# A change to a kernel

A Trainium2 kernel in Tile for eight cores. Each change is traced through the code before it is run; then its result is given, and at the end why.

## The inputs

From the reference program:

~~~python
D_MODEL = 1024
BATCH = 1
SEQ = 256
DEPTH = 2
EPS = 1e-6
SB_HEADS = 8
SB_HEAD_DIM = D_MODEL // 16
SB_WIDTH = SB_HEADS * SB_HEAD_DIM
SB_BLOCK = 128
GLA_HEADS = 4
GLA_DV = D_MODEL // 8
GLA_DK = GLA_DV // 2
GLA_KW = GLA_HEADS * GLA_DK
GLA_VW = GLA_HEADS * GLA_DV
GLA_GATE_RANK = 16
GLA_GATE_NORM = 16.0
GLA_CHUNK = 64
AB_SPLITS = [SB_WIDTH, 2 * SB_WIDTH, 3 * SB_WIDTH,
             3 * SB_WIDTH + GLA_KW, 3 * SB_WIDTH + 2 * GLA_KW,
             3 * SB_WIDTH + 2 * GLA_KW + GLA_VW,
             3 * SB_WIDTH + 2 * GLA_KW + 2 * GLA_VW]
AB_IN = 3 * SB_WIDTH + 2 * GLA_KW + 2 * GLA_VW + GLA_GATE_RANK
AB_MIX = SB_WIDTH + GLA_VW
SGU_WIDTH = 2 * D_MODEL
SGU_GROUPS = 8
SGU_GROUP_DIM = SGU_WIDTH // SGU_GROUPS
SGU_CHUNK = 128
PEER_HEADS = 8
PEER_TOPK = 16
N_KEYS = 128
N_EXPERTS = N_KEYS * N_KEYS
PEER_QDIM = 256
PEER_QHALF = PEER_QDIM // 2
PEER_TOKEN_BLOCK = 128
kernel_name = "hybrid_sb_gla_sgu_peer"
_drawn_inputs = setup_float32
def setup_float32(seed: int = 0) -> dict:
    key = jax.random.key(0)
    ks = jax.random.split(key, 20)
    n_even = (DEPTH + 1) // 2
    n_odd = DEPTH // 2
    nrm = jax.random.normal
    f32 = jnp.float32
    return {
        "x": nrm(ks[0], (BATCH, SEQ, D_MODEL), f32),
        "norm_mix": 1.0 + 0.02 * nrm(ks[1], (DEPTH, D_MODEL), f32),
        "norm_ffn": 1.0 + 0.02 * nrm(ks[2], (DEPTH, D_MODEL), f32),
        "ab_w_in": nrm(ks[3], (n_even, D_MODEL, AB_IN), f32) * D_MODEL ** -0.5,
        "ab_w_alpha2": nrm(ks[4], (n_even, GLA_GATE_RANK, GLA_KW), f32) * GLA_GATE_RANK ** -0.5,
        "ab_b_alpha2": 0.1 * nrm(ks[5], (n_even, GLA_KW), f32),
        "ab_gla_norm": 1.0 + 0.02 * nrm(ks[6], (n_even, GLA_VW), f32),
        "ab_w_out": nrm(ks[7], (n_even, AB_MIX, D_MODEL), f32) * AB_MIX ** -0.5,
        "c_w_in": nrm(ks[8], (n_odd, D_MODEL, 2 * SGU_WIDTH), f32) * D_MODEL ** -0.5,
        "c_v_norm": 1.0 + 0.02 * nrm(ks[9], (n_odd, SGU_WIDTH), f32),
        "c_w_spatial": nrm(ks[10], (n_odd, SGU_GROUPS, SGU_CHUNK, SGU_CHUNK), f32) * SGU_CHUNK ** -0.5,
        "c_b_spatial": 1.0 + 0.02 * nrm(ks[11], (n_odd, SGU_GROUPS, SGU_CHUNK), f32),
        "c_w_out": nrm(ks[12], (n_odd, SGU_WIDTH, D_MODEL), f32) * SGU_WIDTH ** -0.5,
        "peer_w_q": nrm(ks[13], (DEPTH, D_MODEL, PEER_HEADS * PEER_QDIM), f32) * D_MODEL ** -0.5,
        "peer_subkeys": nrm(ks[14], (DEPTH, PEER_HEADS, 2, N_KEYS, PEER_QHALF), f32) * PEER_QHALF ** -0.5,
        "peer_u": nrm(ks[15], (DEPTH, N_EXPERTS, D_MODEL), f32) * D_MODEL ** -0.5,
        "peer_v": nrm(ks[16], (DEPTH, N_EXPERTS, D_MODEL), f32) * PEER_HEADS ** -0.5,
        "final_norm": 1.0 + 0.02 * nrm(ks[17], (D_MODEL,), f32),
    }
def setup_float32(seed=0):
    import zlib
    import numpy as np
    out = dict(_drawn_inputs(seed))
    spreads = {}
    factors = {}
    for name, (base, spread) in spreads.items():
        noise = np.random.default_rng([zlib.crc32(name.encode()), seed]).standard_normal(out[name].shape)
        drawn = base * np.exp(spread * noise) if base else spread * noise
        out[name] = __import__('jax').numpy.asarray(drawn.astype(out[name].dtype))
    for name, factor in factors.items():
        out[name] = (out[name] * factor).astype(out[name].dtype)
    return out
def setup_inputs():
    return {k: jnp.asarray(v).astype(jnp.bfloat16) for k, v in setup_float32(0).items()}
~~~

## The kernel

This version passes the check below. Parts that the changes do not touch are left out, as marked.

~~~python
import concourse.bass as bass
import concourse.tile as tile
from concourse import mybir
ALL = ("core_a", "core_b", "hbm")
F32 = mybir.dt.float32
BF = mybir.dt.bfloat16
U16 = mybir.dt.uint16
U32 = mybir.dt.uint32
I32 = mybir.dt.int32
AF = mybir.ActivationFunctionType
OP = mybir.AluOpType
AX = mybir.AxisListType
GROUPS = [list(range(8))]
EPS = 1e-6
NEG = -3.0e38
def input_shard_spec():
    quad = ("core_a", "core_b")
    return {
        "peer_w_q": (None, None, ALL),
        "peer_subkeys": (None, ALL, None, None, None),
        "peer_u": (None, ALL, None),
        "peer_v": (None, ALL, None),
# ... lines 23 to 30 left out
    }
U8MASK = 0xFFFFFF80
PMASK = 0xFFFFFF00
FR = mybir.dt.float32r
def kernel(tc, ins, outs):
# ... lines 36 to 39 left out
    with ExitStack() as ctx:
        cp = ctx.enter_context(tc.sbuf_pool(name="const", bufs=1))
        wk = ctx.enter_context(tc.sbuf_pool(name="work", bufs=1))
        big = ctx.enter_context(tc.sbuf_pool(name="big", bufs=36))
        ps = ctx.enter_context(tc.psum_pool(name="ps", bufs=4))
        pt = ctx.enter_context(tc.psum_pool(name="pt", bufs=2))
        py = ctx.enter_context(tc.psum_pool(name="py", bufs=2))
        ctx.enter_context(tc.manual_schedule(engines={mybir.EngineType.SP, mybir.EngineType.PE}))
        def psum(shape, dt=F32):
            return ps.tile(shape, dt, name="pg")
        def warm(n):
            t = py.tile([128, 128], F32, name="yp")
            for _ in range(n):
                nc.tensor.matmul(t[:], lhsT=ident[:], rhs=ident[:], start=True, stop=True)
        def lnexp():
            nc.scalar.preload_act_table_set("natural_log_exp_and_others")
        gst = cp.tile([40, 128], BF, name="gst")
        nc.scalar.dma_start(out=gst[0:16, :], in_=ins["norm_mix"].rearrange("l (j c) -> (l j) c", c=128))
        nc.scalar.dma_start(out=gst[16:32, :], in_=ins["norm_ffn"].rearrange("l (j c) -> (l j) c", c=128))
        nc.scalar.dma_start(out=gst[32:40, :], in_=ins["final_norm"].rearrange("(j c) -> j c", c=128))
        xt = wk.tile([128, 2, 1024], BF, name="yrecv")
# ... lines 61 to 63 left out
        winb = wk.tile([128, 8, 576], BF, name="winb")
        win = cp.tile([128, 8, 576], FR, name="win")
# ... lines 66 to 84 left out
        xot = cp.tile([128, 2, 128], BF, name="xot")
        nc.sync.dma_start(out=xot[:], in_=xsrc[:, :, bass.ds(pid * 128, 128)])
        wal = cp.tile([16, 64], BF, name="wal")
        nc.sync.dma_start(out=wal[:], in_=ins["ab_w_alpha2"][0])
        vec = cp.tile([128, 4], BF, name="vec")
        nc.vector.memset(vec[:], 0.0)
        with nc.allow_non_contiguous_dma(reason="small column vectors"):
            nc.sync.dma_start(out=vec[64:128, 0:1], in_=ins["ab_b_alpha2"].rearrange("o c -> c o"))
            nc.sync.dma_start(out=vec[64:128, 1:2], in_=ins["ab_gla_norm"].rearrange("o c -> c o"))
            nc.sync.dma_start(out=vec[:, 2:4], in_=ins["c_v_norm"].rearrange("o (k c) -> c (o k)", c=128))
        wo = cp.tile([128, 8, 128], BF, name="wo")
# ... lines 96 to 98 left out
        def load_u(l, rng):
            for i in rng:
                t = big.tile([128, 1024], BF, name="b")
                nc.sync.dma_start(out=t[:], in_=ins["peer_u"][l, i * 128:(i + 1) * 128, :])
                uraw[l][i] = t
        def load_v(l, rng):
            for i in rng:
                t = big.tile([128, 1024], BF, name="b")
                nc.sync.dma_start(out=t[:], in_=ins["peer_v"][l, i * 128:(i + 1) * 128, :])
                vt[l][i] = t
        def flip_u(l, rng, act_only=False):
            for i in rng:
                tp = pt.tile([128, 1024], BF, name="tr")
                for j in range(8):
                    nc.tensor.transpose(tp[:, j * 128:(j + 1) * 128], uraw[l][i][:, j * 128:(j + 1) * 128], ident[:])
                t = big.tile([128, 8, 128], BF, name="b")
                if i % 3 and not act_only:
                    nc.vector.tensor_copy(t[:], tp[:].rearrange("p (j e) -> p j e", j=8))
                else:
                    nc.scalar.activation(t[:], tp[:].rearrange("p (j e) -> p j e", j=8), AF.Copy)
                uT[l][i] = t
        def hold_loads(ap):
            t = wk.tile([1, 8], ap.dtype, name="hold", bufs=4)
            nc.sync.dma_start(out=t[:], in_=ap)
        def load_route(l):
            sk = wk.tile([128, 2, 128], BF, name="sk")
            nc.sync.dma_start(out=sk[:], in_=ins["peer_subkeys"][l, 0].rearrange("h n d -> n h d"))
            wqb = wk.tile([128, 8, 256], BF, name="wqb")
            nc.sync.dma_start(out=wqb[:], in_=ins["peer_w_q"][l].rearrange("(j p) c -> p j c", p=128))
            return sk, wqb
        raw0 = load_route(0)
        load_u(0, range(9))
        cwb = wk.tile([128, 8, 512], BF, name="winb")
        ident = cp.tile([128, 128], BF, name="ident")
# ... lines 133 to 135 left out
        ones = cp.tile([128, 128], BF, name="ones")
        nc.vector.memset(ones[:], 1.0)
        onesr = cp.tile([128, 128], FR, name="onesr")
        nc.vector.tensor_copy(onesr[:], ones[:])
        onesd = cp.tile([128, 128], BF, name="onesd")
        nc.vector.memset(onesd[:], 1.0 / 1024.0)
        onesv = cp.tile([128, 128], BF, name="onesv")
        nc.vector.memset(onesv[:], 1.0 / 128.0)
        tri = cp.tile([128, 128], BF, name="tri")
        nc.gpsimd.affine_select(out=tri[:], in_=ones[:], compare_op=OP.is_ge, fill=0.0, base=0,
                                pattern=[[-1, 128]], channel_multiplier=1)
        negm = cp.tile([128, 384], BF, name="negm")
# ... lines 148 to 151 left out
        biasm = cp.tile([128, 128], BF, name="biasm")
# ... lines 153 to 155 left out
        cmf = cp.tile([128, 128], BF, name="cmf")
# ... lines 157 to 159 left out
        cmask = cp.tile([128, 2, 128], U16, name="cmask")
        for i in range(2):
            nc.vector.tensor_copy(cmask[:, i], cmf[:])
        epst = cp.tile([128, 1], F32, name="epst")
        nc.vector.memset(epst[:], EPS)
        scT = wk.tile([128, 2, 128], BF, name="scT")
        nc.vector.memset(scT[:], 0.0)
        k2 = wk.tile([128, 3, 64], BF, name="k2")
        nc.vector.memset(k2[:], 0.0)
        gp = pt.tile([128, 1024], BF, name="tr")
        nc.tensor.transpose(gp[:, 0:40], gst[:], ident[0:40, 0:40])
        gains = cp.tile([128, 40], F32, name="gains")
        nc.vector.tensor_copy(gains[:], gp[:, 0:40])
        vecf = cp.tile([128, 4], F32, name="vecf")
        nc.vector.tensor_copy(vecf[:], vec[:])
        def rstd_from(dst, src, scale):
            nc.scalar.activation(dst, src, AF.Ln, bias=epst[0:dst.shape[0], 0:1], scale=scale)
            nc.scalar.activation(dst, dst, AF.Exp, scale=-0.5)
        def rsqrt_small(ms, scale):
            m = wk.tile([128, 2], F32, name="nm", bufs=2)
            mh = wk.tile([128, 2], F32, name="nh", bufs=2)
            y = wk.tile([128, 2], F32, name="ny", bufs=2)
            t = wk.tile([128, 2], F32, name="nt", bufs=2)
            nc.vector.tensor_scalar(m[:], ms, scale, EPS, OP.mult, OP.add)
            nc.vector.tensor_scalar(mh[:], ms, -0.5 * scale, -0.5 * EPS, OP.mult, OP.add)
            nc.vector.tensor_scalar(t[:].bitcast(U32), m[:].bitcast(U32), 1, None, OP.logical_shift_right)
            nc.vector.tensor_scalar(y[:].bitcast(U32), t[:].bitcast(U32), -1.0, float(0x5F3759DF), OP.mult, OP.add)
            for _ in range(3):
                for c in range(2):
                    q = slice(c, c + 1)
                    nc.vector.scalar_tensor_tensor(t[:, q], y[:, q], mh[:, q], y[:, q], OP.mult, OP.mult)
                for c in range(2):
                    q = slice(c, c + 1)
                    nc.vector.scalar_tensor_tensor(y[:, q], t[:, q], 1.5, y[:, q], OP.add, OP.mult)
            return y
        ss = wk.tile([128, 2], F32, name="ss")
        ta = wk.tile([128, 4, 256], F32, name="o1")
        tb = wk.tile([128, 4, 256], F32, name="o2")
        td = wk.tile([128, 4, 256], F32, name="sq")
        te = wk.tile([128, 1024], F32, name="ws", bufs=2)
# ... lines 200 to 207 left out
        junk = wk.tile([128, 1024], BF, name="ws", bufs=2)
        rs0 = wk.tile([128, 2], F32, name="rs0")
        xg = wk.tile([128, 8, 258], FR, name="xall")[:, :, 0:256]
        nc.scalar.activation(junk[:], xt[:, 0], AF.Square, accum_out=ss[:, 0:1])
        junk2 = wk.tile([128, 1024], BF, name="wr", bufs=2)
        nc.vector.scalar_tensor_tensor(junk2[:], xt[:, 1], 1.0, xt[:, 1], OP.mult, OP.mult, accum_out=ss[:, 1:2])
        rstd_from(rs0[:], ss[:], 1.0 / 1024.0)
        for i in range(2):
            tp = pt.tile([128, 1024], BF, name="tr")
# ... lines 217 to 220 left out
        diag = wk.tile([128, 2, 128], FR, name="diag")
        for i in range(2):
            nc.vector.tensor_scalar(diag[:, i], ident[:], rs0[:, i:i + 1], None, OP.mult)
        rbp = py.tile([128, 256], F32, name="yp")
        nc.tensor.matmul(rbp[:], lhsT=onesr[:], rhs=diag[:].rearrange("p i t -> p (i t)"), start=True, stop=True)
        rb0 = wk.tile([128, 256], F32, name="rstd")
        nc.scalar.activation(rb0[:], rbp[:], AF.Copy)
        xo_ps = pt.tile([128, 1024], BF, name="tr")
        for i in range(2):
            nc.tensor.transpose(xo_ps[:, i * 128:(i + 1) * 128], xot[:, i], ident[:])
        xpay = cp.tile([128, 258], FR, name="xown")
        xown = xpay[:, 0:256]
        nc.vector.tensor_copy(xown, xo_ps[:, 0:256])
        for k, (o, n, s) in enumerate(pieces):
            if k % 2:
                nc.gpsimd.tensor_copy(win[:, :, o:o + n], winb[:, :, o:o + n])
            else:
                nc.scalar.activation(win[:, :, o:o + n], winb[:, :, o:o + n], AF.Copy)
        def proj(m):
            p = psum([128, 256])
            for j in range(8):
                nc.tensor.matmul(p[:], lhsT=win[:, j, m * 128:(m + 1) * 128], rhs=xg[:, j, :], start=j == 0, stop=j == 7)
            return p
        H = slice(64, 128)
        qT = wk.tile([128, 256], BF, name="qT")
        kT = wk.tile([128, 256], BF, name="kT")
        alr = wk.tile([16, 256], BF, name="alr")
        vtok = wk.tile([128, 2, 192], BF, name="vtok")
# ... lines 249 to 251 left out
        laps = pt.tile([128, 256], F32, name="tr")
# ... lines 253 to 279 left out
        nls = wk.tile([128, 384], BF, name="nls")
# ... lines 281 to 284 left out
        k2p = pt.tile([128, 1024], BF, name="tr")
# ... lines 286 to 295 left out
        kvp = py.tile([128, 3, 128], F32, name="yp")
        for c in range(3):
            nc.tensor.matmul(kvp[H, c], lhsT=k2[:, c], rhs=vtok[:, c // 2, 64:192], start=True, stop=True)
        Sb = wk.tile([128, 3, 128], BF, name="Sb")
# ... lines 300 to 313 left out
        at = wk.tile([128, 384], BF, name="at")
        nc.scalar.activation(at[:], sp[:], AF.Exp)
        mixT = wk.tile([128, 256], BF, name="mixT")
# ... lines 317 to 323 left out
        osq = wk.tile([128, 256], BF, name="osq")
        nc.scalar.activation(osq[:], og[:], AF.Square)
        osb = py.tile([128, 256], F32, name="yp")
        nc.tensor.matmul(osb[0:64, :], lhsT=vtok[:, 0, 0:64], rhs=at[:, 0:256], start=True, stop=False)
        nc.tensor.matmul(osb[0:64, 128:256], lhsT=vtok[:, 1, 0:64], rhs=at[:, 256:384], start=False, stop=True)
        msq = pt.tile([128, 256], F32, name="tr")
# ... lines 330 to 341 left out
        def allgather(dst, src, pattern="R p f -> S p R f"):
            with tc.collective(replica_groups=GROUPS, shared_outs=[dst], sems=1) as cc:
                (recv,) = cc.sems
                inc = cc.remote_dma_broadcast_einops(dst, src, remote_sem=recv, repeat=pattern)
                cc.wait_inc(recv, inc, acquire=[dst])
        def alltoall(dst, src, pattern="R p S f -> S p R f"):
            with tc.collective(replica_groups=GROUPS, shared_outs=[dst], sems=1) as cc:
                (recv,) = cc.sems
                inc = cc.remote_dma_broadcast_einops(dst, src, remote_sem=recv, rearrange=pattern)
                cc.wait_inc(recv, inc, acquire=[dst])
        def share():
            sqo = wk.tile([128, 256], BF, name="sqo")
            nc.scalar.activation(sqo[:], xown, AF.Square)
            mt = py.tile([128, 2], F32, name="yp")
            for i in range(2):
                nc.tensor.matmul(mt[:, i:i + 1], lhsT=sqo[:, i * 128:(i + 1) * 128], rhs=onesd[:, 0:1], start=True, stop=True)
            nc.vector.tensor_copy(xpay[:, 256:258].bitcast(F32), mt[:])
            xall = wk.tile([128, 8, 258], FR, name="xall")
            allgather(xall[:], xpay[:])
            return xall
        def stats(xall):
            ms = wk.tile([128, 2], F32, name="ms")
            nc.vector.tensor_reduce(ms[:], xall[:, :, 256:258].bitcast(F32).rearrange("p r i -> p i r"), AX.X, OP.add)
            rt = rsqrt_small(ms[:], 1.0)
            diag = wk.tile([128, 2, 128], FR, name="diag")
            for i in range(2):
                nc.vector.tensor_scalar(diag[:, i], ident[:], rt[:, i:i + 1], None, OP.mult)
            return rt, diag
        def spread(diag):
            rbp = py.tile([128, 256], F32, name="yp")
            nc.tensor.matmul(rbp[:], lhsT=onesr[:], rhs=diag[:].rearrange("p i t -> p (i t)"), start=True, stop=True)
            return rbp
        mixall = wk.tile([128, 8, 256], BF, name="hT")
        allgather(mixall[:], mixT[:])
        flip_u(0, range(3))
        op_ = psum([128, 256])
        for r in range(8):
            nc.tensor.matmul(op_[:], lhsT=wo[:, r], rhs=mixall[:, r], start=r == 0, stop=r == 7)
        nc.vector.tensor_tensor(xown, xown, op_[:], OP.add)
        iota = cp.tile([128, 128], U32, name="iota")
        nc.gpsimd.iota(iota[:], pattern=[[1, 128]], base=0, channel_multiplier=0)
        code = cp.tile([128, 112], U32, name="code")
        nc.gpsimd.iota(code[:, 0:64], pattern=[[1, 64]], base=0, channel_multiplier=0)
        nc.gpsimd.iota(code[:, 64:112], pattern=[[16, 12], [1, 4]], base=64, channel_multiplier=0)
        iota16 = cp.tile([128, 16, 16], BF, name="iota16")
        nc.gpsimd.iota(iota16[:], pattern=[[1, 16], [0, 16]], base=0, channel_multiplier=0,
                       allow_small_or_imprecise_dtypes=True)
        iotar = cp.tile([128, 128, 8], BF, name="iotar")
        nc.gpsimd.iota(iotar[:], pattern=[[1, 128], [0, 8]], base=0, channel_multiplier=0,
                       allow_small_or_imprecise_dtypes=True)
        def route_weights(l, raw):
            sk, wqb = raw
            tp = pt.tile([128, 1024], BF, name="tr")
            for h in range(2):
                nc.tensor.transpose(tp[:, h * 128:(h + 1) * 128], sk[:, h], ident[:])
            skT = wk.tile([128, 256], FR, name="skT")
            nc.vector.tensor_copy(skT[:], tp[:, 0:256])
            wq = wk.tile([128, 8, 256], FR, name="wq")
            for j in range(8):
                nc.scalar.activation(wq[:, j], wqb[:, j], AF.Copy, scale=gains[:, 16 + 8 * l + j:17 + 8 * l + j])
            return skT, wq
        def peer(l, xall, skT, wq, mid=None, fill=None, on_sel=None, on_y=None):
            rt, diag = stats(xall)
            xgb = wk.tile([128, 3, 256], BF, name="ysend")
            nc.gpsimd.tensor_tensor(xgb[:], xall[:, 5:8, 0:256],
                                    gains[:, 21 + 8 * l:24 + 8 * l].unsqueeze(2).to_broadcast([128, 3, 256]), OP.mult)
            qp = psum([128, 2, 256])
            qb = wk.tile([128, 2, 256], FR, name="qb")
# ... lines 410 to 413 left out
            rbp = spread(diag)
            rb = wk.tile([128, 256], F32, name="rstd")
            nc.scalar.activation(rb[:], rbp[:], AF.Copy)
            h = wk.tile([128, 8, 256], BF, name="hT")
            nc.gpsimd.tensor_tensor(h[:, 5:8], xgb[:], rb[:].unsqueeze(1).to_broadcast([128, 3, 256]), OP.mult)
            for j in range(5):
                nc.vector.scalar_tensor_tensor(h[:, j], xall[:, j, 0:256], gains[:, 16 + 8 * l + j:17 + 8 * l + j], rbp[:],
                                               OP.mult, OP.mult)
            emb = wk.tile([128, 2, 2, 128], F32, name="o1")
            val = wk.tile([128, 2, 2, 16], F32, name="val")
            rep = wk.tile([128, 2, 2, 128], F32, name="o2")
# ... lines 425 to 432 left out
            if l == 0:
                flip_u(0, (9, 10), act_only=True)
            A = wk.tile([128, 16, 256], BF, name="A")
            def act(i):
                p = psum([128, 2, 256])
                for k in range(2):
                    for j in range(8):
                        nc.tensor.matmul(p[:, k], lhsT=uT[l][i + k][:, j], rhs=h[:, j], start=j == 0, stop=j == 7)
                nc.scalar.activation(A[:, i:i + 2], p[:], AF.Gelu)
            cand = wk.tile([128, 2, 112], F32, name="ws", bufs=2)
            crep = wk.tile([128, 2, 112], F32, name="ws", bufs=2)
            best = wk.tile([128, 2, 16], F32, name="best")
            sel = wk.tile([128, 2, 3, 16], BF, name="sel")
            nb = wk.tile([128, 2], F32, name="nb")
            es = wk.tile([128, 2], F32, name="es")
            ex = wk.tile([128, 2, 16], F32, name="ex")
            den = wk.tile([128, 2, 16], F32, name="den")
            rth = wk.tile([128, 2], F32, name="rth")
            ab = wk.tile([128, 2, 2, 16], U32, name="ab")
            fi = wk.tile([128, 2, 2, 16], U32, name="fi")
            abf = wk.tile([128, 2, 2, 16], BF, name="abf")
            fif = wk.tile([128, 2, 2, 16], BF, name="fif")
            dec = wk.tile([128, 4, 16, 16], BF, name="sq")
# ... lines 456 to 502 left out
            for i in (0, 2, 4, 6):
                act(i)
                if l == 0 and i < 6:
                    flip_u(0, ((11, 12), (13, 14), (15,))[i // 2], act_only=True)
            if l == 1:
                act(8)
            tp = pt.tile([128, 1024], BF, name="tr")
# ... lines 510 to 512 left out
            ssend = wk.tile([16, 8, 3, 32], BF, name="ssend")
            nc.vector.tensor_copy(ssend[:], tp[0:16, 0:768].rearrange("p (v s t) -> p s v t", v=3, s=8))
            rsel = wk.tile([128, 3, 32], BF, name="rsel")
# ... lines 516 to 518 left out
            if l == 0:
                act(8)
# ... lines 521 to 524 left out
            for hf in range(2):
                o1 = wk.tile([128, 2, 128, 8], BF, name="o1")
                o2 = wk.tile([128, 2, 128, 8], BF, name="o2")
                for e in range(2):
                    t8 = slice(hf * 16 + e * 8, hf * 16 + e * 8 + 8)
                    def bcast(v):
                        return rsel[:, v, t8].unsqueeze(1).to_broadcast([128, 128, 8])
                    nc.vector.tensor_tensor(o2[:, e], iotar[:], bcast(1), OP.is_equal)
                    nc.vector.tensor_tensor(o1[:, e], iotar[:], bcast(0), OP.is_equal)
                    nc.vector.tensor_tensor(o1[:, e], o1[:, e], bcast(2), OP.mult)
                ws = wk.tile([128, 8, 16, 16], BF, name="ws", bufs=2)
# ... lines 536 to 540 left out
                wr = wk.tile([128, 8, 16, 16], BF, name="wr", bufs=2)
# ... lines 542 to 547 left out
            ysend = wk.tile([128, 2, 8, 128], BF, name="ysend")
            yr = wk.tile([128, 2, 8, 128], BF, name="yrecv")
            xv = xown.rearrange("p (r h t) -> p h r t", r=8, h=2)
            for hf in range(2):
# ... lines 552 to 555 left out
                for d4 in range(2):
                    yp = py.tile([128, 4, 128], F32, name="yp")
# ... lines 558 to 575 left out
        xall = share()
        flip_u(0, range(3, 9))
        cw = cp.tile([128, 8, 512], FR, name="win")
        cwo = cp.tile([128, 16, 128], BF, name="cwo")
        wsp = cp.tile([128, 128], BF, name="wsp")
        bsp = cp.tile([128, 128], BF, name="bsp")
        wspT = cp.tile([128, 128], BF, name="wspT")
        csrc = ins["c_w_in"][0].rearrange("(j p) c -> p j c", p=128)
        hold_loads(mixall[0:1, 0, 0:8])
# ... lines 585 to 588 left out
        def late_v0(rsel):
            hold_loads(rsel[0:1, 0, 0:8])
            load_v(0, range(12, 16))
            nc.sync.dma_start(out=wsp[:], in_=ins["c_w_spatial"][0, 0])
            nc.sync.dma_start(out=bsp[:], in_=ins["c_b_spatial"][0].to_broadcast([128, 128]))
            nc.sync.dma_start(out=cwb[:, :, 256:512], in_=csrc[:, :, bass.ds(pid * 256 + 2048, 256)])
            nc.sync.dma_start(out=cwb[:, :, 0:256], in_=csrc[:, :, bass.ds(pid * 256, 256)])
        def late_u1(yr):
            hold_loads(yr[0:1, 0, 0, 0:8])
            load_u(1, range(8, 16))
        nxt = {}
        def prep_c(last):
            hold_loads(last[0:1, 0, 0, 0:8])
            nxt["raw"] = load_route(1)
            nc.sync.dma_start(out=cwo[:], in_=ins["c_w_out"][0].rearrange("(k p) c -> p k c", p=128))
            load_u(1, range(8))
            for j in range(8):
                nc.scalar.activation(cw[:, j, 256:512], cwb[:, j, 256:512], AF.Copy, scale=gains[:, 8 + j:9 + j])
            for j in range(8):
                nc.scalar.activation(cw[:, j, 0:256], cwb[:, j, 0:256], AF.Copy, scale=gains[:, 8 + j:9 + j])
            tp = pt.tile([128, 1024], BF, name="tr")
            nc.tensor.transpose(tp[:, 0:128], wsp[:], ident[:])
            nc.vector.tensor_copy(wspT[:], tp[:, 0:128])
            nc.gpsimd.affine_select(out=wspT[:], in_=wspT[:], compare_op=OP.is_ge, fill=0.0, base=0,
                                    pattern=[[1, 128]], channel_multiplier=-1)
        peer(0, xall, *rw, mid=prep_c, fill=lambda: flip_u(1, range(3)), on_sel=late_v0, on_y=late_u1)
        xall = share()
        flip_u(1, range(3, 10))
        vps = psum([128, 2, 256])
# ... lines 618 to 620 left out
        rt, diag = stats(xall)
        ups = psum([128, 2, 256])
# ... lines 623 to 625 left out
        rbp = spread(diag)
        rb = wk.tile([128, 256], F32, name="rstd")
        nc.scalar.activation(rb[:], rbp[:], AF.Copy)
        vg = wk.tile([128, 2, 256], BF, name="vg")
        vsq = wk.tile([128, 2, 256], BF, name="qb")
        vss = wk.tile([128, 2], F32, name="vss")
        for i in range(2):
            nc.scalar.activation(vg[:, i], vps[:, i], AF.Gelu, scale=rt[:, i:i + 1])
        for i in range(2):
            nc.scalar.activation(vsq[:, i], vg[:, i], AF.Square, accum_out=vss[:, i:i + 1])
        vsa = wk.tile([128, 8, 2], F32, name="vsa")
        allgather(vsa[:], vss[:])
        flip_u(1, range(10, 14))
        un = wk.tile([128, 2, 256], F32, name="o1")
        nc.vector.tensor_tensor(un[:], ups[:], rb[:].unsqueeze(1).to_broadcast([128, 2, 256]), OP.mult)
        ug = wk.tile([128, 2, 256], BF, name="o2")
        nc.scalar.activation(ug[:], un[:], AF.Gelu)
        rv = wk.tile([128, 2], F32, name="rv")
        nc.vector.tensor_reduce(rv[:], vsa[:].rearrange("p r i -> p i r"), AX.X, OP.add)
        rv = rsqrt_small(rv[:], 1.0 / 2048.0)
        wn = wk.tile([128, 2, 128], BF, name="wn")
        for n in range(2):
            nc.vector.tensor_scalar(wn[:, n], wspT[:], rv[:, n:n + 1], None, OP.mult)
        mx = psum([128, 2, 256])
        for m in range(2):
            for n in range(2):
                nc.tensor.matmul(mx[:, m, n * 128:(n + 1) * 128], lhsT=vg[:, n, m * 128:(m + 1) * 128], rhs=wn[:, n],
                                 start=True, stop=True)
        zt = wk.tile([128, 2, 256], BF, name="zt")
        mf = wk.tile([128, 2, 256], F32, name="o1")
        for m in range(2):
            nc.vector.scalar_tensor_tensor(mf[:, m].rearrange("p (n t) -> p n t", n=2),
                                           mx[:, m].rearrange("p (n t) -> p n t", n=2), vecf[:, 2 + m:3 + m],
                                           bsp[:].unsqueeze(1).to_broadcast([128, 2, 128]), OP.mult, OP.add)
        nc.vector.tensor_tensor(zt[:], mf[:], ug[:], OP.mult)
        gfin = wk.tile([128, 1024], BF, name="winb")
        zall = wk.tile([128, 8, 512], BF, name="A")
        allgather(zall[:], zt[:].rearrange("p m t -> p (m t)"))
        rw = route_weights(1, nxt["raw"])
        flip_u(1, range(14, 16))
        op_ = psum([128, 256])
# ... lines 667 to 671 left out
        xall = share()
        warm(40)
        hold_loads(xall[0:1, 0, 0:8].bitcast(F32))
        load_v(1, range(12))
        def late_v1(rsel):
            hold_loads(rsel[0:1, 0, 0:8])
            load_v(1, range(12, 16))
            nc.sync.dma_start(out=gfin[:], in_=ins["final_norm"].rearrange("(o d) -> o d", o=1).to_broadcast([128, 1024]))
        peer(1, xall, *rw, on_sel=late_v1)
        xb = wk.tile([128, 256], BF, name="sqo")
        nc.vector.tensor_copy(xb[:], xown)
        xf = wk.tile([128, 8, 256], BF, name="hT")
        allgather(xf[:], xb[:])
        ot = wk.tile([128, 2, 1024], BF, name="yrecv")
        fs = wk.tile([128, 2], F32, name="fs")
        tps = []
        odst = out[0].rearrange("(i p) d -> p i d", p=128)
        for i in range(2):
            tp = pt.tile([128, 1024], BF, name="tr")
            for j in range(8):
                nc.tensor.transpose(tp[:, j * 128:(j + 1) * 128], xf[:, j, i * 128:(i + 1) * 128], ident[:])
            junk = wk.tile([128, 1024], BF, name="ws", bufs=2)
            nc.scalar.activation(junk[:], tp[:], AF.Square, accum_out=fs[:, i:i + 1])
            tps.append(tp)
        rf = rsqrt_small(fs[:], 1.0 / 1024.0)
        for i in range(2):
            nc.vector.scalar_tensor_tensor(ot[:, i], tps[i][:], rf[:, i:i + 1], gfin[:], OP.mult, OP.mult)
            nc.sync.dma_start(out=odst[:, i], in_=ot[:, i])
~~~

## The check

Each version is built for the chip and then run in the instruction-level simulator with its race detector on. The run must end, and the outputs must be finite and agree with the reference within bounds. A version can fail by a data race, a semaphore race, a deadlock, NaN or inf, wrong values, a read of memory that it has not written, or a refusal by the build. The simulator fills memory that was never written with NaN and refuses most reads of bytes that still belong to an earlier tile. Tile gives a tile its slot at its first write; tiles of one tag take their slots in the order in which the code first writes them, while other ready work may be reordered; a deadlock over slots is found when the kernel is built. The race detector takes semaphore waits and drains, with what follows from them, as order. Queue order serves between TensorE's matmuls and transposes, except in the row-tile case below; on another engine it does not order a compute instruction's write after an earlier compute instruction's read, whatever the distance. It also counts as data races, when nothing orders them, two engines on one PSUM bank and 32-partition quadrant, reads included; two matmuls from different row tiles of one tiling mode into one bank and quadrant; and two Pool instructions in which different Q7 cores both read or both write the same 16 partitions, the cores being counted from each operand's start partition. A wait on an engine's compute instruction covers its earlier compute instructions. Most reads of SBUF or PSUM bytes last written under another tensor's name are refused, padding included.

## Change 1, to the kernel above

~~~diff
--- before.py
+++ after.py
@@ -28,6 +28,7 @@
         "ab_w_alpha2": (None, None, quad),
         "ab_b_alpha2": (None, quad),
         "ab_gla_norm": (None, ALL),
+        "final_norm": (ALL,),
     }
 U8MASK = 0xFFFFFF80
 PMASK = 0xFFFFFF00
@@ -53,10 +54,9 @@
                 nc.tensor.matmul(t[:], lhsT=ident[:], rhs=ident[:], start=True, stop=True)
         def lnexp():
             nc.scalar.preload_act_table_set("natural_log_exp_and_others")
-        gst = cp.tile([40, 128], BF, name="gst")
+        gst = cp.tile([32, 128], BF, name="gst")
         nc.scalar.dma_start(out=gst[0:16, :], in_=ins["norm_mix"].rearrange("l (j c) -> (l j) c", c=128))
         nc.scalar.dma_start(out=gst[16:32, :], in_=ins["norm_ffn"].rearrange("l (j c) -> (l j) c", c=128))
-        nc.scalar.dma_start(out=gst[32:40, :], in_=ins["final_norm"].rearrange("(j c) -> j c", c=128))
         xt = wk.tile([128, 2, 1024], BF, name="yrecv")
         xsrc = ins["x"][0].rearrange("(i p) d -> p i d", p=128)
         for i in range(2):
@@ -86,12 +86,12 @@
         nc.sync.dma_start(out=xot[:], in_=xsrc[:, :, bass.ds(pid * 128, 128)])
         wal = cp.tile([16, 64], BF, name="wal")
         nc.sync.dma_start(out=wal[:], in_=ins["ab_w_alpha2"][0])
-        vec = cp.tile([128, 4], BF, name="vec")
+        vec = cp.tile([128, 3], BF, name="vec")
         nc.vector.memset(vec[:], 0.0)
         with nc.allow_non_contiguous_dma(reason="small column vectors"):
             nc.sync.dma_start(out=vec[64:128, 0:1], in_=ins["ab_b_alpha2"].rearrange("o c -> c o"))
             nc.sync.dma_start(out=vec[64:128, 1:2], in_=ins["ab_gla_norm"].rearrange("o c -> c o"))
-            nc.sync.dma_start(out=vec[:, 2:4], in_=ins["c_v_norm"].rearrange("o (k c) -> c (o k)", c=128))
+            nc.sync.dma_start(out=vec[:, 2:3], in_=ins["final_norm"].rearrange("(c o) -> c o", o=1))
         wo = cp.tile([128, 8, 128], BF, name="wo")
         nc.sync.dma_start(out=wo[0:64], in_=ins["ab_w_out"][0, 0:512, :].rearrange("(r p) c -> p r c", p=64))
         nc.sync.dma_start(out=wo[64:128], in_=ins["ab_w_out"][0, 512:1024, :].rearrange("(r p) c -> p r c", p=64))
@@ -167,30 +167,17 @@
         k2 = wk.tile([128, 3, 64], BF, name="k2")
         nc.vector.memset(k2[:], 0.0)
         gp = pt.tile([128, 1024], BF, name="tr")
-        nc.tensor.transpose(gp[:, 0:40], gst[:], ident[0:40, 0:40])
-        gains = cp.tile([128, 40], F32, name="gains")
-        nc.vector.tensor_copy(gains[:], gp[:, 0:40])
-        vecf = cp.tile([128, 4], F32, name="vecf")
+        nc.tensor.transpose(gp[:, 0:32], gst[:], ident[0:32, 0:32])
+        gains = cp.tile([128, 32], F32, name="gains")
+        nc.vector.tensor_copy(gains[:], gp[:, 0:32])
+        vecf = cp.tile([128, 3], F32, name="vecf")
         nc.vector.tensor_copy(vecf[:], vec[:])
         def rstd_from(dst, src, scale):
             nc.scalar.activation(dst, src, AF.Ln, bias=epst[0:dst.shape[0], 0:1], scale=scale)
             nc.scalar.activation(dst, dst, AF.Exp, scale=-0.5)
-        def rsqrt_small(ms, scale):
-            m = wk.tile([128, 2], F32, name="nm", bufs=2)
-            mh = wk.tile([128, 2], F32, name="nh", bufs=2)
+        def rstd_small(ms, scale):
             y = wk.tile([128, 2], F32, name="ny", bufs=2)
-            t = wk.tile([128, 2], F32, name="nt", bufs=2)
-            nc.vector.tensor_scalar(m[:], ms, scale, EPS, OP.mult, OP.add)
-            nc.vector.tensor_scalar(mh[:], ms, -0.5 * scale, -0.5 * EPS, OP.mult, OP.add)
-            nc.vector.tensor_scalar(t[:].bitcast(U32), m[:].bitcast(U32), 1, None, OP.logical_shift_right)
-            nc.vector.tensor_scalar(y[:].bitcast(U32), t[:].bitcast(U32), -1.0, float(0x5F3759DF), OP.mult, OP.add)
-            for _ in range(3):
-                for c in range(2):
-                    q = slice(c, c + 1)
-                    nc.vector.scalar_tensor_tensor(t[:, q], y[:, q], mh[:, q], y[:, q], OP.mult, OP.mult)
-                for c in range(2):
-                    q = slice(c, c + 1)
-                    nc.vector.scalar_tensor_tensor(y[:, q], t[:, q], 1.5, y[:, q], OP.add, OP.mult)
+            rstd_from(y[:], ms, scale)
             return y
         ss = wk.tile([128, 2], F32, name="ss")
         ta = wk.tile([128, 4, 256], F32, name="o1")
@@ -218,6 +205,8 @@
                 nc.tensor.transpose(tp[:, j * 128:(j + 1) * 128], xt[:, i, j * 128:(j + 1) * 128], ident[:])
             nc.vector.tensor_tensor(xg[:, :, i * 128:(i + 1) * 128], tp[:].rearrange("p (j t) -> p j t", j=8),
                                     gains[:, 0:8].unsqueeze(2).to_broadcast([128, 8, 128]), OP.mult)
+            if i == 0:
+                warm(16)
         diag = wk.tile([128, 2, 128], FR, name="diag")
         for i in range(2):
             nc.vector.tensor_scalar(diag[:, i], ident[:], rs0[:, i:i + 1], None, OP.mult)
@@ -225,12 +214,6 @@
         nc.tensor.matmul(rbp[:], lhsT=onesr[:], rhs=diag[:].rearrange("p i t -> p (i t)"), start=True, stop=True)
         rb0 = wk.tile([128, 256], F32, name="rstd")
         nc.scalar.activation(rb0[:], rbp[:], AF.Copy)
-        xo_ps = pt.tile([128, 1024], BF, name="tr")
-        for i in range(2):
-            nc.tensor.transpose(xo_ps[:, i * 128:(i + 1) * 128], xot[:, i], ident[:])
-        xpay = cp.tile([128, 258], FR, name="xown")
-        xown = xpay[:, 0:256]
-        nc.vector.tensor_copy(xown, xo_ps[:, 0:256])
         for k, (o, n, s) in enumerate(pieces):
             if k % 2:
                 nc.gpsimd.tensor_copy(win[:, :, o:o + n], winb[:, :, o:o + n])
@@ -313,7 +296,7 @@
         nc.tensor.matmul(sp[:, 256:384], lhsT=ident[:], rhs=biasm[:], start=False, stop=True)
         at = wk.tile([128, 384], BF, name="at")
         nc.scalar.activation(at[:], sp[:], AF.Exp)
-        mixT = wk.tile([128, 256], BF, name="mixT")
+        mixT = wk.tile([128, 256], FR, name="mixT")
         og = psum([128, 256])
         for i in range(2):
             nc.tensor.matmul(og[:, i * 128:(i + 1) * 128], lhsT=vtok[:, i, 64:192], rhs=scT[:, i], start=True, stop=False)
@@ -339,6 +322,8 @@
         nc.vector.scalar_tensor_tensor(eg[H], og[H], vecf[H, 1:2], eg[H], OP.mult, OP.mult)
         nc.vector.tensor_tensor(mixT[H], eg[H], rg[H], OP.mult)
         nc.scalar.activation(mixT[0:64], osb[0:64], AF.Copy)
+        wor = wk.tile([128, 8, 128], FR, name="ysend")
+        nc.gpsimd.tensor_copy(wor[:], wo[:])
         def allgather(dst, src, pattern="R p f -> S p R f"):
             with tc.collective(replica_groups=GROUPS, shared_outs=[dst], sems=1) as cc:
                 (recv,) = cc.sems
@@ -351,7 +336,9 @@
                 cc.wait_inc(recv, inc, acquire=[dst])
         def share():
             sqo = wk.tile([128, 256], BF, name="sqo")
-            nc.scalar.activation(sqo[:], xown, AF.Square)
+            with tc.manual_schedule(engines={mybir.EngineType.Activation}):
+                nc.scalar.activation(sqo[:], xown, AF.Square)
+                lnexp()
             mt = py.tile([128, 2], F32, name="yp")
             for i in range(2):
                 nc.tensor.matmul(mt[:, i:i + 1], lhsT=sqo[:, i * 128:(i + 1) * 128], rhs=onesd[:, 0:1], start=True, stop=True)
@@ -362,7 +349,7 @@
         def stats(xall):
             ms = wk.tile([128, 2], F32, name="ms")
             nc.vector.tensor_reduce(ms[:], xall[:, :, 256:258].bitcast(F32).rearrange("p r i -> p i r"), AX.X, OP.add)
-            rt = rsqrt_small(ms[:], 1.0)
+            rt = rstd_small(ms[:], 1.0)
             diag = wk.tile([128, 2, 128], FR, name="diag")
             for i in range(2):
                 nc.vector.tensor_scalar(diag[:, i], ident[:], rt[:, i:i + 1], None, OP.mult)
@@ -371,12 +358,18 @@
             rbp = py.tile([128, 256], F32, name="yp")
             nc.tensor.matmul(rbp[:], lhsT=onesr[:], rhs=diag[:].rearrange("p i t -> p (i t)"), start=True, stop=True)
             return rbp
-        mixall = wk.tile([128, 8, 256], BF, name="hT")
+        mixall = wk.tile([128, 8, 256], FR, name="A")
         allgather(mixall[:], mixT[:])
+        xo_ps = pt.tile([128, 1024], BF, name="tr")
+        for i in range(2):
+            nc.tensor.transpose(xo_ps[:, i * 128:(i + 1) * 128], xot[:, i], ident[:])
+        xpay = cp.tile([128, 258], FR, name="xown")
+        xown = xpay[:, 0:256]
+        nc.vector.tensor_copy(xown, xo_ps[:, 0:256])
         flip_u(0, range(3))
         op_ = psum([128, 256])
         for r in range(8):
-            nc.tensor.matmul(op_[:], lhsT=wo[:, r], rhs=mixall[:, r], start=r == 0, stop=r == 7)
+            nc.tensor.matmul(op_[:], lhsT=wor[:, r], rhs=mixall[:, r], start=r == 0, stop=r == 7)
         nc.vector.tensor_tensor(xown, xown, op_[:], OP.add)
         iota = cp.tile([128, 128], U32, name="iota")
         nc.gpsimd.iota(iota[:], pattern=[[1, 128]], base=0, channel_multiplier=0)
@@ -402,22 +395,25 @@
             return skT, wq
         def peer(l, xall, skT, wq, mid=None, fill=None, on_sel=None, on_y=None):
             rt, diag = stats(xall)
-            xgb = wk.tile([128, 3, 256], BF, name="ysend")
-            nc.gpsimd.tensor_tensor(xgb[:], xall[:, 5:8, 0:256],
-                                    gains[:, 21 + 8 * l:24 + 8 * l].unsqueeze(2).to_broadcast([128, 3, 256]), OP.mult)
+            xgb = wk.tile([128, 4, 256], F32, name="ysend")
             qp = psum([128, 2, 256])
             qb = wk.tile([128, 2, 256], FR, name="qb")
             for f in range(2):
                 for j in range(8):
                     nc.tensor.matmul(qp[:, f], lhsT=wq[:, j, f * 128:(f + 1) * 128], rhs=xall[:, j, 0:256], start=j == 0, stop=j == 7)
                 nc.scalar.activation(qb[:, f], qp[:, f], AF.Copy)
-            rbp = spread(diag)
+                if f == 0:
+                    rbp = spread(diag)
+            gc = 16 + 8 * l
             rb = wk.tile([128, 256], F32, name="rstd")
             nc.scalar.activation(rb[:], rbp[:], AF.Copy)
+            for j in range(4, 8):
+                nc.scalar.activation(xgb[:, j - 4], xall[:, j, 0:256], AF.Copy, scale=gains[:, gc + j:gc + j + 1])
             h = wk.tile([128, 8, 256], BF, name="hT")
-            nc.gpsimd.tensor_tensor(h[:, 5:8], xgb[:], rb[:].unsqueeze(1).to_broadcast([128, 3, 256]), OP.mult)
-            for j in range(5):
-                nc.vector.scalar_tensor_tensor(h[:, j], xall[:, j, 0:256], gains[:, 16 + 8 * l + j:17 + 8 * l + j], rbp[:],
+            for j in (4, 6):
+                nc.gpsimd.tensor_tensor(h[:, j:j + 2], xgb[:, j - 4:j - 2], rb[:].unsqueeze(1).to_broadcast([128, 2, 256]), OP.mult)
+            for j in range(4):
+                nc.vector.scalar_tensor_tensor(h[:, j], xall[:, j, 0:256], gains[:, gc + j:gc + j + 1], rbp[:],
                                                OP.mult, OP.mult)
             emb = wk.tile([128, 2, 2, 128], F32, name="o1")
             val = wk.tile([128, 2, 2, 16], F32, name="val")
@@ -431,7 +427,7 @@
                                                iota[:].unsqueeze(1).to_broadcast([128, 2, 128]),
                                                OP.bitwise_and, OP.bitwise_or)
             if l == 0:
-                flip_u(0, (9, 10), act_only=True)
+                flip_u(0, (7, 8), act_only=True)
             A = wk.tile([128, 16, 256], BF, name="A")
             def act(i):
                 p = psum([128, 2, 256])
@@ -502,10 +498,11 @@
                     nc.vector.tensor_reduce(sel[:, i, 0:2], dec[:, 2 * i:2 * i + 2].rearrange("p f c k -> p f k c"), AX.X, OP.add)
             for i in (0, 2, 4, 6):
                 act(i)
-                if l == 0 and i < 6:
-                    flip_u(0, ((11, 12), (13, 14), (15,))[i // 2], act_only=True)
-            if l == 1:
-                act(8)
+                if l == 0:
+                    flip_u(0, ((9,), (10,), (11,), (12, 13))[i // 2], act_only=True)
+            act(8)
+            if l == 0:
+                flip_u(0, (14, 15), act_only=True)
             tp = pt.tile([128, 1024], BF, name="tr")
             for i in range(2):
                 for v in range(3):
@@ -516,8 +513,6 @@
             alltoall(rsel[:].rearrange("p v t -> p (v t)"), ssend[:].rearrange("p s v t -> p s (v t)"), "R k S f -> S (R k) f")
             if on_sel is not None:
                 on_sel(rsel)
-            if l == 0:
-                act(8)
             act(10)
             act(12)
             Av = A[:].rearrange("p i (r h t) -> p h i r t", r=8, h=2)
@@ -574,14 +569,15 @@
                 nc.vector.tensor_tensor(xv[:, hf], xv[:, hf], yo[:].rearrange("p (r t) -> p r t", r=8), OP.add)
         rw = route_weights(0, raw0)
         xall = share()
-        flip_u(0, range(3, 9))
+        flip_u(0, range(3, 7))
         cw = cp.tile([128, 8, 512], FR, name="win")
         cwo = cp.tile([128, 16, 128], BF, name="cwo")
         wsp = cp.tile([128, 128], BF, name="wsp")
-        bsp = cp.tile([128, 128], BF, name="bsp")
+        bsp = cp.tile([1, 128], BF, name="bsp")
+        vnb = cp.tile([128, 256], BF, name="vnb")
         wspT = cp.tile([128, 128], BF, name="wspT")
         csrc = ins["c_w_in"][0].rearrange("(j p) c -> p j c", p=128)
-        hold_loads(mixall[0:1, 0, 0:8])
+        hold_loads(mixall[0:1, 0, 0:8].bitcast(F32))
         load_u(0, range(9, 12))
         hold_loads(xall[0:1, 0, 0:8].bitcast(F32))
         load_u(0, range(12, 16))
@@ -590,12 +586,13 @@
             hold_loads(rsel[0:1, 0, 0:8])
             load_v(0, range(12, 16))
             nc.sync.dma_start(out=wsp[:], in_=ins["c_w_spatial"][0, 0])
-            nc.sync.dma_start(out=bsp[:], in_=ins["c_b_spatial"][0].to_broadcast([128, 128]))
+            nc.sync.dma_start(out=bsp[:], in_=ins["c_b_spatial"][0, 0:1, :])
+            nc.sync.dma_start(out=vnb[:], in_=ins["c_v_norm"][0:1, :].to_broadcast([128, 256]))
             nc.sync.dma_start(out=cwb[:, :, 256:512], in_=csrc[:, :, bass.ds(pid * 256 + 2048, 256)])
             nc.sync.dma_start(out=cwb[:, :, 0:256], in_=csrc[:, :, bass.ds(pid * 256, 256)])
         def late_u1(yr):
             hold_loads(yr[0:1, 0, 0, 0:8])
-            load_u(1, range(8, 16))
+            load_u(1, range(8, 12))
         nxt = {}
         def prep_c(last):
             hold_loads(last[0:1, 0, 0, 0:8])
@@ -613,7 +610,9 @@
                                     pattern=[[1, 128]], channel_multiplier=-1)
         peer(0, xall, *rw, mid=prep_c, fill=lambda: flip_u(1, range(3)), on_sel=late_v0, on_y=late_u1)
         xall = share()
-        flip_u(1, range(3, 10))
+        hold_loads(xall[0:1, 0, 0:8].bitcast(F32))
+        load_u(1, range(12, 16))
+        flip_u(1, range(3, 7))
         vps = psum([128, 2, 256])
         for i in range(2):
             for j in range(8):
@@ -626,43 +625,42 @@
         rbp = spread(diag)
         rb = wk.tile([128, 256], F32, name="rstd")
         nc.scalar.activation(rb[:], rbp[:], AF.Copy)
+        vf = wk.tile([128, 2, 256], F32, name="ysend")
         vg = wk.tile([128, 2, 256], BF, name="vg")
-        vsq = wk.tile([128, 2, 256], BF, name="qb")
+        vsq = wk.tile([128, 2, 256], F32, name="qb")
         vss = wk.tile([128, 2], F32, name="vss")
-        for i in range(2):
-            nc.scalar.activation(vg[:, i], vps[:, i], AF.Gelu, scale=rt[:, i:i + 1])
-        for i in range(2):
-            nc.scalar.activation(vsq[:, i], vg[:, i], AF.Square, accum_out=vss[:, i:i + 1])
-        vsa = wk.tile([128, 8, 2], F32, name="vsa")
-        allgather(vsa[:], vss[:])
-        flip_u(1, range(10, 14))
         un = wk.tile([128, 2, 256], F32, name="o1")
-        nc.vector.tensor_tensor(un[:], ups[:], rb[:].unsqueeze(1).to_broadcast([128, 2, 256]), OP.mult)
         ug = wk.tile([128, 2, 256], BF, name="o2")
-        nc.scalar.activation(ug[:], un[:], AF.Gelu)
+        with tc.manual_schedule(engines={mybir.EngineType.Activation}):
+            for i in range(2):
+                nc.scalar.activation(vf[:, i], vps[:, i], AF.Gelu, scale=rt[:, i:i + 1])
+            nc.scalar.activation(vsq[:, 1], vf[:, 1], AF.Square, accum_out=vss[:, 1:2])
+            nc.vector.scalar_tensor_tensor(vsq[:, 0], vf[:, 0], 1.0, vf[:, 0], OP.mult, OP.mult, accum_out=vss[:, 0:1])
+            vsa = wk.tile([128, 8, 2], F32, name="vsa")
+            allgather(vsa[:], vss[:])
+            nc.vector.tensor_tensor(un[:], ups[:], rb[:].unsqueeze(1).to_broadcast([128, 2, 256]), OP.mult)
+            nc.scalar.activation(ug[:], un[:], AF.Gelu)
+            lnexp()
+        nc.gpsimd.tensor_tensor(vg[:], vf[:], vnb[:].unsqueeze(1).to_broadcast([128, 2, 256]), OP.mult)
         rv = wk.tile([128, 2], F32, name="rv")
         nc.vector.tensor_reduce(rv[:], vsa[:].rearrange("p r i -> p i r"), AX.X, OP.add)
-        rv = rsqrt_small(rv[:], 1.0 / 2048.0)
+        rv = rstd_small(rv[:], 1.0 / 2048.0)
         wn = wk.tile([128, 2, 128], BF, name="wn")
         for n in range(2):
             nc.vector.tensor_scalar(wn[:, n], wspT[:], rv[:, n:n + 1], None, OP.mult)
         mx = psum([128, 2, 256])
         for m in range(2):
             for n in range(2):
-                nc.tensor.matmul(mx[:, m, n * 128:(n + 1) * 128], lhsT=vg[:, n, m * 128:(m + 1) * 128], rhs=wn[:, n],
-                                 start=True, stop=True)
+                t = slice(n * 128, (n + 1) * 128)
+                nc.tensor.matmul(mx[:, m, t], lhsT=vg[:, n, m * 128:(m + 1) * 128], rhs=wn[:, n], start=True, stop=False)
+                nc.tensor.matmul(mx[:, m, t], lhsT=ones[0:1, :], rhs=bsp[:], start=False, stop=True)
         zt = wk.tile([128, 2, 256], BF, name="zt")
-        mf = wk.tile([128, 2, 256], F32, name="o1")
         for m in range(2):
-            nc.vector.scalar_tensor_tensor(mf[:, m].rearrange("p (n t) -> p n t", n=2),
-                                           mx[:, m].rearrange("p (n t) -> p n t", n=2), vecf[:, 2 + m:3 + m],
-                                           bsp[:].unsqueeze(1).to_broadcast([128, 2, 128]), OP.mult, OP.add)
-        nc.vector.tensor_tensor(zt[:], mf[:], ug[:], OP.mult)
-        gfin = wk.tile([128, 1024], BF, name="winb")
+            nc.vector.tensor_tensor(zt[:, m], mx[:, m], ug[:, m], OP.mult)
         zall = wk.tile([128, 8, 512], BF, name="A")
         allgather(zall[:], zt[:].rearrange("p m t -> p (m t)"))
         rw = route_weights(1, nxt["raw"])
-        flip_u(1, range(14, 16))
+        flip_u(1, range(7, 12))
         op_ = psum([128, 256])
         for r in range(8):
             for m in range(2):
@@ -670,30 +668,37 @@
                                  start=r + m == 0, stop=r * 2 + m == 15)
         nc.vector.tensor_tensor(xown, xown, op_[:], OP.add)
         xall = share()
-        warm(40)
+        flip_u(1, range(12, 16))
         hold_loads(xall[0:1, 0, 0:8].bitcast(F32))
         load_v(1, range(12))
         def late_v1(rsel):
             hold_loads(rsel[0:1, 0, 0:8])
             load_v(1, range(12, 16))
-            nc.sync.dma_start(out=gfin[:], in_=ins["final_norm"].rearrange("(o d) -> o d", o=1).to_broadcast([128, 1024]))
         peer(1, xall, *rw, on_sel=late_v1)
-        xb = wk.tile([128, 256], BF, name="sqo")
-        nc.vector.tensor_copy(xb[:], xown)
-        xf = wk.tile([128, 8, 256], BF, name="hT")
+        xb = wk.tile([128, 260], BF, name="xb")
+        sqo = wk.tile([128, 256], BF, name="sqo")
+        with tc.manual_schedule(engines={mybir.EngineType.Activation}):
+            nc.scalar.activation(sqo[:], xown, AF.Square)
+            lnexp()
+        nc.vector.tensor_scalar(xb[:, 0:256], xown, vecf[:, 2:3], None, OP.mult)
+        mt = py.tile([128, 2], F32, name="yp")
+        for i in range(2):
+            nc.tensor.matmul(mt[:, i:i + 1], lhsT=sqo[:, i * 128:(i + 1) * 128], rhs=onesd[:, 0:1], start=True, stop=True)
+        nc.vector.tensor_copy(xb[:, 256:260].bitcast(F32), mt[:])
+        xf = wk.tile([128, 8, 260], BF, name="A")
         allgather(xf[:], xb[:])
+        warm(30)
+        ms = wk.tile([128, 2], F32, name="ms")
+        nc.vector.tensor_reduce(ms[:], xf[:, :, 256:260].bitcast(F32).rearrange("p r i -> p i r"), AX.X, OP.add)
+        rf = rstd_small(ms[:], 1.0)
         ot = wk.tile([128, 2, 1024], BF, name="yrecv")
-        fs = wk.tile([128, 2], F32, name="fs")
-        tps = []
         odst = out[0].rearrange("(i p) d -> p i d", p=128)
-        for i in range(2):
+        for i in (1, 0):
             tp = pt.tile([128, 1024], BF, name="tr")
             for j in range(8):
                 nc.tensor.transpose(tp[:, j * 128:(j + 1) * 128], xf[:, j, i * 128:(i + 1) * 128], ident[:])
-            junk = wk.tile([128, 1024], BF, name="ws", bufs=2)
-            nc.scalar.activation(junk[:], tp[:], AF.Square, accum_out=fs[:, i:i + 1])
-            tps.append(tp)
-        rf = rsqrt_small(fs[:], 1.0 / 1024.0)
-        for i in range(2):
-            nc.vector.scalar_tensor_tensor(ot[:, i], tps[i][:], rf[:, i:i + 1], gfin[:], OP.mult, OP.mult)
+            if i:
+                nc.scalar.activation(ot[:, i], tp[:], AF.Copy, scale=rf[:, i:i + 1])
+            else:
+                nc.vector.tensor_scalar(ot[:, i], tp[:], rf[:, i:i + 1], None, OP.mult)
             nc.sync.dma_start(out=odst[:, i], in_=ot[:, i])
~~~

### Trace

1. The hunks in order.
   - Spec: `final_norm` becomes sharded over `ALL`.
   - `gst` and `gains` go from 40 to 32 rows/columns. `vec`/`vecf` go to 3 columns, with column 2 from `final_norm`.
   - `rsqrt_small` (VectorE) becomes `rstd_small` (ScalarE Ln/Exp). Tags `nm`, `nh`, `nt` go.
   - `warm(16)` is added on `yp`. `xo_ps`/`xpay` move after the first allgather.
   - `mixT` becomes FR. `wor` is new on tag `ysend`. `mixall` becomes FR on tag `A`.
   - `share()` gets a manual ScalarE block.
   - `peer`: `xgb` becomes F32 [128,4,256], `spread` moves between the two `f` trips, and the flips are re-dealt.
   - SGU: `bsp` is [1,128], `vnb` and `vf` are new, the bias comes by matmul, and loads and flips move.
   - Tail: `xb`/`xf` are 260 wide, the statistics are gathered, and `gfin` goes.

2. Final gain. `vec[:, 2:3]` takes `ins["final_norm"].rearrange("(c o) -> c o", o=1)`. A shard of 1024/8 = 128 elements gives [128,1]. Does row c match channel pid*128+c of `xown`? `xot` is cut at `pid * 128`. The `ab_gla_norm` line uses the same `ALL` for per-core data; `input_shard_spec` is partly left out, so the rank mapping is not printed beyond that. `tensor_scalar(xb[:, 0:256], xown, vecf[:, 2:3], ...)` multiplies per channel, and the row norm taken from `xown` itself is unaffected. `gp[:, 0:32]` with `ident[0:32, 0:32]` fits 32 rows. Printed uses of `gains` stop at 16+8+7 = 31. No printed line reads a removed column.

3. `rstd_small`. It computes `exp(-0.5*ln(scale*ms + EPS))`, the same reciprocal square root that the removed VectorE steps gave. `epst` is written at setup, and `y` is written before Exp reads it in place. The Trainium skill puts `exp` off by up to 165 ULP measured, negligible here. The `ny` order is peer 0's rt, SGU's rt, rv, peer 1's rt, rf. With two slots, SGU's rt is last read by the `vf` Gelu and `spread`, both before peer 1's rt. This closes.

4. `mixT` and `wor`. Is the FR product legal? Both operands are FR: `wor` from a GpSimd copy (as `win` is made) and `mixall` from `mixT`, whose halves [0:64] and `H` are written by ScalarE and VectorE under that name. GpSimd touches SBUF only. `wor` is 8*128*4 = 4096 bytes, equal to `ysend`'s 2*8*128*2. It is last read by the `op_` matmuls; `xgb` comes after a `share()` that depends on `op_`.

5. Tag `A`. `mixall` is 8*256*4 = 8192 bytes, and `A` is 16*256*2 = 8192. Its readers are the `op_` matmuls and `hold_loads(mixall[...].bitcast(F32))`, all coded before `A`'s first write. Then come `A` of layer 0, `zall` at 8192, `A` of layer 1, and `xf` at 8*260*2 = 4160. Each earlier tile's readers precede the next writer in the code, so no slot cycle arises. The collective names the destination in `shared_outs` and `wait_inc` names it in `acquire`, so arrival is tied to that tile.

6. `xpay` moves later. First use after the move is `nc.vector.tensor_copy(xown, ...)`, then the addition of `op_`. `share` names them only when called later. `xo_ps` in `tr` is released by that copy before the three flips need slots.

7. Flips and `big`, 36 slots. Layer 0: 0–2, then 3–6, then 7,8. After act(0),(2),(4),(6) come 9; 10; 11; 12,13; after act(8), 14,15. act(6) reads 6,7; act(8) reads 8,9; act(10) 10,11; act(12) 12,13. Each is flipped before use. Does the count overrun? 16 u tiles plus 16 v is 32, plus a flip's transient of one or two, below 36. Layer 1 loads 0–7 and 8–11 around layer 0's v tiles: at most 16+12 = 28 before the fill's 3 copies. Loads 12–15 come after `share`. Flips 3–6, 7–11 and 12–15 follow their loads, all before peer 1. `load_v(1, range(12))` then gives 28, and 32 with the late four. No deadlock.

8. `peer`. `xgb` is 4*256*4 = 4096 bytes. ScalarE fills its rows 0–3 from `xall` 4–7; GpSimd's j=4 reads rows 0,1 and j=6 reads rows 2,3. VectorE fills `h` 0–3, so all eight are written. Both Pool operations cover all 128 partitions, so each core keeps its own 16. `rbp` lives in one of two `yp` slots and is read before the later `yp` tiles. GpSimd reads `rb`, not PSUM.

9. Manual ScalarE blocks. In SGU the order is two Gelus, Square, Gelu of `un`, `lnexp()`. `un` needs `ups` and `rb`, both coded earlier, and nothing in the block needs a later ScalarE result. The collective needs `vss`, whose columns are written by ScalarE (1) and VectorE (0), both coded before it. In `share()`, Square needs only `xown`. Code order is feasible.

10. SGU mix. `vnb` is loaded by SP in `late_v0`, well before the `vg` multiply, as [128,256] from the shard's 256 values; the old (k c) layout also had 2*128. Moving this channel gain ahead of a sum over tokens is equivalent. Is the bias right? `lhsT=ones[0:1, :]`, `rhs=bsp[:]` adds b[t] to every channel, without gain or rv, as before.

11. Bits in `mx`. The tile is 2*256*4 = 2048 bytes, one bank. Each of four trips does start=True then start=False at once on the same columns. The Trainium skill says the next `first_mm` clears the bank's bits, not its data, so finished quarters survive. Could K=1 be another row tile racing the K=128 one? All K=1 matmuls share row position 0, and the K=128 matmul uses the whole array: these are not two different row tiles of one tiling mode. Queue order serves.

12. Other SGU tags. `vf` (2048 bytes) on `ysend` follows the sent `ysend`. `vsq` F32 is 2048 bytes, same as `qb`. `un` is on `o1` and `ug` on `o2`; `ug` is read by `zt` before peer 1's `rep`.

13. Tail. `xb[:, 256:260].bitcast(F32)` starts at byte 512, and a row of 520 bytes is a multiple of 4, so `xf`'s F32 view is aligned. All 260 columns are written: 256 by the multiply, 4 by the `mt` copy. `onesd` holds 1/1024, so summing eight cores gives the mean and scale 1.0 is right. `mt[:, i]` and `tp` both have token on partition, so `rf[:, i]` matches. Each `ot` half is written before its DMA.

14. Space. Growth is `mixT` +512, `xb` +520 and `vnb` +512, less the removed small tiles: about 1.5 KiB. The total is not formed here.

15. Forecast. No step reached a failure. The riskiest new access is the K=1 accumulation into `mx`; it is closed by each `start=False` following its own `start=True` at once in PE order. Next is `mixall` on tag `A`, closed by its last reads preceding `A`. Remaining doubts are the unformed space total and the unprinted shard mapping. A pass is expected.

Verdict before the run: it passes the check (chance of passing: 82 in 100).

### Result

The version produced NaN or inf.

~~~text
concourse.bass_interp.WorkerFailure: Worker process crashed during simulation: 3 (exit code 1), 4 (exit code 1)
Worker 3 raised bass_rust.NonfiniteError: xb_2440 has 2 nan elements, 0.006009615384615385%
(The other workers' errors are in this exception's `raised`, and on stderr.)
~~~

## Trying a fix

The message names worker 3's `xb`: 2 NaN elements, 0.006009615384615385%, which is 2 of 128*260 = 33280 bf16 elements. Worker 4's text is not printed. The multiply fills columns 0:256; `nc.vector.tensor_copy(xb[:, 256:260].bitcast(F32), mt[:])` puts two fp32 sums in the other four. Each sum's low half, read as the tile's BF, is arbitrary mantissa bits; exponent bits all ones with a nonzero fraction make a NaN. That chance is about 1/256, over 256 low halves a core. `allgather(xf[:], xb[:])` reads them as bf16 elements. Step 13 checked only alignment. The repair can send four genuine bf16 values without coarse rounding: a rounded sum and its remainder, added after the gather. `xpay` and `vss` already carry sums at four-byte width; no other printed payload has the slip.

~~~diff
--- before.py
+++ after.py
@@ -685,10 +685,13 @@
         for i in range(2):
             nc.tensor.matmul(mt[:, i:i + 1], lhsT=sqo[:, i * 128:(i + 1) * 128], rhs=onesd[:, 0:1], start=True, stop=True)
-        nc.vector.tensor_copy(xb[:, 256:260].bitcast(F32), mt[:])
+        nc.vector.tensor_copy(xb[:, 256:258], mt[:])
+        nc.vector.scalar_tensor_tensor(xb[:, 258:260], xb[:, 256:258], -1.0, mt[:], OP.mult, OP.add)
         xf = wk.tile([128, 8, 260], BF, name="A")
         allgather(xf[:], xb[:])
         warm(30)
         ms = wk.tile([128, 2], F32, name="ms")
-        nc.vector.tensor_reduce(ms[:], xf[:, :, 256:260].bitcast(F32).rearrange("p r i -> p i r"), AX.X, OP.add)
+        msp = wk.tile([128, 4], F32, name="den")
+        nc.vector.tensor_reduce(msp[:], xf[:, :, 256:260].rearrange("p r i -> p i r"), AX.X, OP.add)
+        nc.vector.tensor_tensor(ms[:], msp[:, 0:2], msp[:, 2:4], OP.add)
         rf = rstd_small(ms[:], 1.0)
         ot = wk.tile([128, 2, 1024], BF, name="yrecv")
~~~

Every element sent is now a finite bf16 number, and sum plus remainder keeps about 16 significant bits, ample for a bf16 output. The payload stays 260 wide. `msp` takes 16 bytes in the existing `den` slot, so no space is added; the last readers of peer 1's `den` likely lie in left-out lines but precede it in code. The remainder reads one PSUM operand only. What remains is a fault in the tail that the crash hid. Chance of passing: 88 in 100.

The patched version passed the check.

The run confirms that the sums packed as raw halves were the fault; it was not repeated on a chip. The patch cures it in the data: every element sent is now a real bf16 number. It gives up the exact fp32 sum and adds VectorE work before and after the gather. "Step 13 checked only alignment" is false: it also checked coverage, scale and token placement. The last readers of `den` are a guess at left-out lines.

## Why change 1 failed

The simulator tested `xb` for NaN in the dtype that the tile is declared in, as the message's percentage shows by counting bf16 elements. Likely the test fires where the broadcast reads `xb`; the message names no instruction. Before the change the last gather carried only `xown` rounded to bf16, and the statistics were taken after it, so no fp32 value was split.

On a chip the failing version's bytes would be copied and read back as F32 unharmed; only the checker objects.

The trace in hindsight. Step 13 went wrong. It assumed that raw fp32 halves are harmless in a tile whose own dtype is BF, and never asked what those halves are when `xb[:]` itself is the collective's operand.

The printed code showed it. In `share()` the similar packing is safe because `xpay` is declared FR, four bytes wide, and `256:258` is bitcast to F32 at the same width, so no value is split. The check lists NaN as a failure, and 256 sums per core at about one NaN pattern in 258 low halves make one near certain over eight cores, if the low halves are spread evenly.

Step 15 therefore ranked the K=1 accumulation first for risk when the BF packing deserved it; the patched version passed with that accumulation unchanged. Step 3 has a slip without effect: `spread` reads `diag`, not `rt`; it is the `diag` multiply in `stats` that reads `rt`, and the slot argument stands.

To carry over. When fp32 values are packed by `bitcast` into a tile of a narrower float dtype and the whole tile is then sent or read in that dtype, check whether a low half can spell NaN or inf. Send each value as genuine elements of the tile's dtype, such as a rounded part and its remainder, or use a carrier as wide as the value.
